# A change to a kernel

A Trainium2 kernel in Tile. Each change is traced through the code before it is run; then its result is given, and at the end why.

## The inputs

From the reference program:

~~~python
D_MODEL = 2048
BATCH = 1
SEQ = 256
DEPTH = 2
DEC_BATCH = 1
DEC_SEQ = 64
PAST_LEN = 512
CHUNK = 64
N_EVEN = (DEPTH + 1) // 2
N_ODD = DEPTH // 2
MLA_HEADS = 8
Q_RANK = 512
KV_RANK = 512
NOPE_DIM = 128
ROPE_DIM = 64
V_DIM = 128
ROPE_THETA = 10000.0
MLA_SCALE = (NOPE_DIM + ROPE_DIM) ** -0.5
MLA_QBLK = 128
MASK_NEG = -1e30
POOL_WINDOWS = (2, 4, 8, 16)
POOL_GROUPS = len(POOL_WINDOWS)
POOL_WIDTH = D_MODEL - MLA_HEADS * V_DIM
POOL_GROUP_DIM = POOL_WIDTH // POOL_GROUPS
POOL_KEEP = max(POOL_WINDOWS) - 1
IN_EVEN = Q_RANK + KV_RANK + ROPE_DIM + POOL_WIDTH
C_HEADS = 16
HEAD_F = 128
HEAD_I = D_MODEL // C_HEADS
C_FDIM = C_HEADS * HEAD_F
C_IDIM = C_HEADS * HEAD_I
IN_ODD = 2 * C_FDIM + 2 * C_IDIM
HGRN_BLK = 32
F_MIN = 1e-30
D_FF = 5632
CONV_W = 3
EPS = 1e-6
kernel_name = "mla_pool_hgrn2_convffn_stream_step"
F32 = jnp.float32
~~~

The reference program's inputs, by name, type and shape:

~~~text
x_prompt: float32 [1, 256, 2048]
x_sample: float32 [1, 64, 2048]
cache_mla_latent: float32 [1, 1, 512, 512]
cache_mla_krope: float32 [1, 1, 512, 64]
state_pool: float32 [1, 1, 15, 1024]
state_hgrn: float32 [1, 1, 16, 128, 128]
state_ffn_conv: float32 [2, 1, 2, 11264]
g_mix: float32 [2, 2048]
g_ffn: float32 [2, 2048]
g_final: float32 [2048]
w_in_a: float32 [1, 2048, 2112]
g_qa: float32 [1, 512]
w_qb: float32 [1, 512, 1536]
g_kva: float32 [1, 512]
w_uk: float32 [1, 512, 8, 128]
w_uv: float32 [1, 512, 8, 128]
w_pool: float32 [1, 4, 256, 256]
pool_scale: float32 [1, 1024]
w_out_a: float32 [1, 2048, 2048]
w_in_c: float32 [1, 2048, 8192]
lb_param: float32 [1, 2048]
g_onorm: float32 [1, 128]
w_out_c: float32 [1, 2048, 2048]
w_up: float32 [2, 2048, 11264]
conv_w: float32 [2, 3, 11264]
conv_b: float32 [2, 11264]
w_down: float32 [2, 5632, 2048]
~~~

## The kernel

This version passes the check below. Parts that the changes do not touch are left out, as marked.

~~~python
import numpy as np
import concourse.bacc as bacc
import concourse.bass as bass
import concourse.tile as tile
from concourse import mybir
from concourse.bass_utils import run_bass_kernel_spmd
F32 = mybir.dt.float32
F32R = mybir.dt.float32r
U8 = mybir.dt.uint8
AF = mybir.ActivationFunctionType
ALU = mybir.AluOpType
AX = mybir.AxisListType
P = 128
D = 2048
KD = D // P
LP, LS = 256, 64
T = LP + LS
PAST = 512
NKEY = T + PAST
DFF = 5632
MFF = DFF // P
QF = 11
NQ = MFF // QF
HEADS = 8
RD = 64
SCALE = (128 + RD) ** -0.5
CHEADS = 16
EPS = 1e-6
F_MIN = 1e-30
WINDOWS = (2, 4, 8, 16)
KEEP = 15
SUB = 8
CH = 8
RAW = 4
AHEAD = 3
NTILES = 6160
V_MIX, V_FFN, V_FIN, V_QA, V_KVA, V_PS, V_LB, V_ON, V_CNT, NV = 0, 32, 64, 80, 84, 88, 96, 112, 113, 129
LEVELS = (1, 2, 4, 8, 16, 32, 64)
class Trunk:
    def __init__(self, nc, tc, io):
        self.nc, self.tc, self.io = nc, tc, io
        self.order = []
        self.uid = 0
        self.pending = []
        self.bgs = []
        self.next_hi = self.next_lo = 0
    def name(self, s="t"):
        self.uid += 1
        return f"{s}{self.uid}"
    def psum(self):
        return self.ps.tile([P, 512], F32, tag="ps", name=self.name("ps"))
    def quad(self, dt=F32):
        return self.qp.tile([P, 4, T], dt, tag="q", name=self.name("q"))
    def tmp(self, tag, shape, dt=F32, bufs=2, pool=None):
        return (pool or self.tp).tile(shape, dt, tag=tag, bufs=bufs, name=self.name(tag))
    def load_chunk(self, c):
        if c * CH >= NTILES:
            return
        t = self.wp.tile([P, CH, P], F32, tag="raw", bufs=RAW, name=self.name("raw"))
        self.nc.sync.dma_start(t, self.io["w"][c].rearrange("p (t m) -> p t m", t=CH))
        self.raw[c] = t
    def split_hi(self, s):
        per = CH // SUB
        c, o = s // per, (s % per) * SUB
        hi = self.wp.tile([P, SUB, P], F32R, tag="whi", bufs=AHEAD + 1, name=self.name("whi"))
        self.nc.scalar.copy(hi, self.raw[c][:, o:o + SUB])
        self.whl[s] = [hi, None]
    def split_lo(self, s):
        per = CH // SUB
        c, o = s // per, (s % per) * SUB
        lo = self.wp.tile([P, SUB, P], F32R, tag="wlo", bufs=AHEAD + 1, name=self.name("wlo"))
        self.nc.vector.tensor_tensor(lo, self.raw[c][:, o:o + SUB], self.whl[s][0].bitcast(F32), op=ALU.subtract)
        self.whl[s][1] = lo
        if o + SUB == CH:
            del self.raw[c]
            self.load_chunk(c + RAW)
    def start_stream(self):
        self.raw, self.whl = {}, {}
        for c in range(RAW):
            self.load_chunk(c)
    def split_ahead(self, hi, lo):
        last = NTILES // SUB - 1
        while self.next_hi <= min(hi, last):
            self.split_hi(self.next_hi)
            self.next_hi += 1
        while self.next_lo <= min(lo, last):
            self.split_lo(self.next_lo)
            self.next_lo += 1
    def next_w(self, key, k, m):
        n = len(self.order)
        self.order.append((key, k, m))
        s, i = divmod(n, SUB)
        if i == 0:
            self.whl.pop(s - 1, None)
            self.split_ahead(s + AHEAD, s + AHEAD - 1)
        if i == 5:
            self.split_ahead(-1, s + AHEAD)
        hi, lo = self.whl[s]
        self.wpos = hi, lo, i
        return hi[:, i], lo[:, i]
    def next_w2(self, key, k, m):
        self.next_w(key, k, m)
        self.next_w(key, k, m + 1)
        hi, lo, i = self.wpos
        assert i % 2 == 1
        return tuple(t[:, i - 1:i + 1].rearrange("p a m -> p (a m)") for t in (hi, lo))
    def later(self, tiles, fn):
        self.pending.append([tiles, fn])
    def flush(self):
        while self.pending:
            todo, self.pending = self.pending, []
            for _, fn in todo:
                fn()
    def tick(self):
        for e in self.pending:
            e[0] -= 1
        due = [e for e in self.pending if e[0] <= 0]
        if due:
            self.pending = [e for e in self.pending if e[0] > 0]
            for e in due:
                e[1]()
        for e in list(self.bgs):
            e[1] -= 1
            if e[1] <= 0:
                self.step_bg(e)
    def add_bg(self, gen, delay):
        self.bgs.append([gen, delay])
    def step_bg(self, e):
        try:
            e[1] = next(e[0])
        except StopIteration:
            self.bgs.remove(e)
    def drain_bg(self):
        while self.bgs:
            self.step_bg(self.bgs[0])
    def mm(self, acc, key, k, m, xs, first, last):
        wh, wl = self.next_w(key, k, m)
        xh, xl = xs
        t = self.nc.tensor
        t.matmul(acc, wh, xh, start=first, stop=False)
        t.matmul(acc, wh, xl, start=False, stop=False)
        t.matmul(acc, wl, xh, start=False, stop=last)
        self.tick()
    def gemm(self, key, ms, ks, xs, evac, first=1, rest=1, tail=0, on_k=None, before=None):
        groups = [ms[:first]]
        i = first
        while i < len(ms):
            groups.append(ms[i:i + rest])
            i += rest
        for gi, g in enumerate(groups):
            accs = [self.psum()[:, :T] for _ in g]
            if gi == 0 and tail:
                steps = [(j, k) for j in range(len(g)) for k in ks[:-tail]]
                steps += [(j, k) for j in range(len(g)) for k in ks[-tail:]]
            else:
                steps = [(j, k) for k in ks for j in range(len(g))]
            for j, k in steps:
                if gi == 0 and on_k is not None and j == 0:
                    on_k(k)
                self.mm(accs[j], key, k, g[j], xs(k), k == ks[0], k == ks[-1])
            if gi == 0 and before is not None:
                before()
            for j, m in enumerate(g):
                evac(m, accs[j])
    def split_scaled(self, hi, lo, src, g, wait=0):
        self.nc.scalar.activation(hi, src, AF.Copy, scale=g)
        self.soon(wait, lambda: self.nc.vector.scalar_tensor_tensor(
            lo, src, g, hi.bitcast(F32), op0=ALU.mult, op1=ALU.subtract))
    def split_plain(self, hi, lo, src, wait=0):
        self.nc.scalar.copy(hi, src)
        self.soon(wait, lambda: self.nc.vector.tensor_tensor(lo, src, hi.bitcast(F32), op=ALU.subtract))
    def soon(self, wait, fn):
        if wait:
            self.later(wait, fn)
        else:
            fn()
    def new_ssq(self):
        return self.cp.tile([P, T], F32, tag="ssq", bufs=2, name=self.name("ssq"))
    def add_sq(self, ssq, src, first, wait=0):
        nc = self.nc
        if first:
            nc.scalar.activation(ssq, src, AF.Square)
        else:
            sq = self.cp.tile([P, T], F32, tag="sq", bufs=2, name=self.name("sq"))
            nc.scalar.activation(sq, src, AF.Square)
            self.soon(wait, lambda: nc.vector.tensor_add(ssq, ssq, sq))
    def std(self, ssq, n):
        p = self.psum()[:, :T]
        self.nc.tensor.matmul(p, self.ones, ssq, start=True, stop=True)
        std = self.cp.tile([P, T], F32, tag="std", bufs=1, name=self.name("std"))
        self.nc.scalar.activation(std, p, AF.Sqrt, bias=self.eps, scale=1.0 / n)
        return std
    def rstd(self, std, tag="rstd", bufs=2):
        r = self.cp.tile([P, T], F32, tag=tag, bufs=bufs, name=self.name(tag))
        self.nc.vector.reciprocal(r, std)
        return r
    def vec(self, i):
        return self.vecs[:, i:i + 1]
    def xt(self, k):
        return self.x[k // 4][:, k % 4]
    def begin_norm(self, gbase):
        self.xh = [self.quad(F32R) for _ in range(4)]
        self.xl = [self.quad(F32R) for _ in range(4)]
        self.ssq = self.new_ssq()
        self.gbase = gbase
    def prep(self, k, wait=2):
        src = self.xt(k)
        self.split_scaled(self.xh[k // 4][:, k % 4], self.xl[k // 4][:, k % 4], src, self.vec(self.gbase + k), wait)
        self.add_sq(self.ssq, src, k == 0, wait)
    def end_norm(self):
        std = self.std(self.ssq, D)
        def end():
            self.r = self.rstd(std)
        self.later(3, end)
    def spread(self, held, evac, start=4, step=4):
        self.later(start, self.end_norm)
        for i, (m, acc) in enumerate(held):
            self.later(start + 7 + step * i, lambda m=m, acc=acc: evac(m, acc))
    def xs(self, k):
        return self.xh[k // 4][:, k % 4], self.xl[k // 4][:, k % 4]
    def add_x(self, m, acc):
        self.nc.vector.tensor_add(self.xt(m), acc, self.xt(m))
    def run(self):
        nc, tc, io = self.nc, self.tc, self.io
        with (
            tc.tile_pool(name="cp", bufs=1) as self.cp,
            tc.tile_pool(name="wp", bufs=1) as self.wp,
            tc.tile_pool(name="qp", bufs=20) as self.qp,
            tc.tile_pool(name="ps", bufs=8, space=bass.MemoryType.PSUM) as self.ps,
        ):
            cp = self.cp
            self.vecs = cp.tile([P, NV], F32, name="vecs")
            nc.scalar.dma_start(self.vecs, io["vecs"])
            self.x = [self.quad() for _ in range(4)]
            nc.scalar.dma_start(self.x[0], io["x"][0])
            self.start_stream()
            for i in range(1, 4):
                nc.scalar.dma_start(self.x[i], io["x"][i])
            self.mats = cp.tile([P, 3, P], F32, name="mats")
            nc.gpsimd.dma_start(self.mats, io["mats"])
            self.ones, self.ident, self.perm = (self.mats[:, i] for i in range(3))
            self.eps = cp.tile([P, 1], F32, name="eps")
            nc.gpsimd.memset(self.eps, EPS)
            self.layer0()
            self.ffn(0, V_MIX + KD)
            self.layer1()
            self.ffn(1, None)
            self.final()
        assert len(self.order) == NTILES, len(self.order)
    def layer0(self):
        nc, tc, io = self.nc, self.tc, self.io
        with tc.tile_pool(name="l0", bufs=1) as self.tp:
            tp = self.tp
            self.latT = tp.tile([P, 4, NKEY], F32, name="latT")
            self.kpe = tp.tile([P, NKEY], F32, name="kpe")
            self.latn = tp.tile([P, 7, 512], F32, name="latn")
            self.rope = tp.tile([P, 2, T], F32, name="rope")
            for dst, src in (
                (self.rope, io["rope"]), (self.latT[:, :, T:], io["latT"]),
                (self.kpe[:, T:], io["kpe"]),
                (self.latn[LS:, 2], io["latn"][LS:, 0]), (self.latn[:, 3:], io["latn"][:, 1:]),
            ):
                nc.gpsimd.dma_start(dst, src)
            with tc.tile_pool(name="l0a", bufs=1) as self.sp:
                ys = self.project()
                self.flush()
            with tc.tile_pool(name="l0b", bufs=1) as self.sp:
                self.attention(ys)
    def project(self):
        nc, io = self.nc, self.io
        poolst = self.sp.tile([P, 8, KEEP], F32, name="poolst")
        poolout = self.sp.tile([P, 8, 2, KEEP], F32, name="poolout")
        nc.gpsimd.dma_start(poolst, io["poolst"])
        self.split_ahead(0, 0)
        self.begin_norm(V_MIX)
        for k in range(3):
            self.prep(k, 0)
        self.split_ahead(1, 1)
        def on_k(k):
            if k + 3 < KD:
                self.prep(k + 3)
        ckv = self.quad()
        st = {}
        def evac_kv(m, acc):
            if m == 0:
                st["ssq"] = self.new_ssq()
            nc.vector.tensor_tensor(ckv[:, m], acc, self.r, op=ALU.mult)
            self.add_sq(st["ssq"], ckv[:, m], m == 0, 2)
        pre = []
        self.gemm("kv", list(range(4)), list(range(KD)), self.xs, lambda m, acc: pre.append((m, acc)), first=4,
                  on_k=on_k)
        self.spread(pre, evac_kv)
        def evac_rope(m, acc):
            kr = self.tmp("kr", [P, T], bufs=1)
            nc.vector.tensor_tensor(kr, acc, self.r, op=ALU.mult)
            self.later(4, lambda: self.rotate(kr, [(self.kpe[:, :T], slice(0, P))]))
            self.later(8, lambda: nc.gpsimd.dma_start(io["o_kpe"], self.kpe[:RD, :T]))
        self.gemm("rope", [0], list(range(KD)), self.xs, evac_rope)
        def lat_std():
            st["std"] = self.std(st["ssq"], 512)
        def lat_norm():
            rkv = self.rstd(st["std"], tag="rkv", bufs=1)
            for m in range(4):
                nc.vector.scalar_tensor_tensor(
                    self.latT[:, m, :T], ckv[:, m], self.vec(V_KVA + m), rkv, op0=ALU.mult, op1=ALU.mult)
            nc.gpsimd.dma_start(io["o_lat"], self.latT[:, :, :T])
            self.lath, self.latl = self.quad(F32R), self.quad(F32R)
            nc.scalar.copy(self.lath[:, :, :LP], self.latT[:, :, :LP])
            self.later(4, lambda: nc.vector.tensor_tensor(
                self.latl[:, :, :LP], self.latT[:, :, :LP], self.lath[:, :, :LP].bitcast(F32), op=ALU.subtract))
        def lat_tr(i, n):
            p = self.psum()
            for m in range(4):
                nc.tensor.transpose(p[:, m * P:(m + 1) * P], self.latT[:, m, i * P:(i + 1) * P], self.ident)
            nc.scalar.copy(self.latn[:n, i], p[:n])
        self.later(16, lat_std)
        self.later(20, lat_norm)
        for i, n in enumerate((P, P, LS)):
            self.later(40 + 4 * i, lambda i=i, n=n: lat_tr(i, n))
        cq = self.quad()
        sq = {}
        def evac_q(m, acc):
            if m == 0:
                sq["ssq"] = self.new_ssq()
                sq["h"], sq["l"] = self.quad(F32R), self.quad(F32R)
            nc.vector.tensor_tensor(cq[:, m], acc, self.r, op=ALU.mult)
            self.add_sq(sq["ssq"], cq[:, m], m == 0, 2)
            self.split_scaled(sq["h"][:, m], sq["l"][:, m], cq[:, m], self.vec(V_QA + m), 2)
        self.gemm("q", list(range(4)), list(range(KD)), self.xs, evac_q)
        def q_std():
            sq["std"] = self.std(sq["ssq"], 512)
        def q_norm():
            self.rq = self.rstd(sq["std"], tag="rq", bufs=1)
        self.later(8, q_std)
        self.later(11, q_norm)
        self.qn = (sq["h"], sq["l"])
        ph = [self.quad(F32R) for _ in range(2)]
        pl = [self.quad(F32R) for _ in range(2)]
        NE = KEEP + LP + KEEP + LS
        def evac_z(m, acc):
            g = m // 2
            w = WINDOWS[g]
            z = self.tmp("z", [P, NE], pool=self.sp)
            nc.gpsimd.memset(z[:, :KEEP], 0.0)
            nc.gpsimd.tensor_copy(z[:, KEEP + LP:2 * KEEP + LP], poolst[:, m])
            nc.vector.tensor_tensor(z[:, KEEP:KEEP + LP], acc[:, :LP], self.r[:, :LP], op=ALU.mult)
            nc.vector.tensor_tensor(z[:, 2 * KEEP + LP:], acc[:, LP:], self.r[:, LP:], op=ALU.mult)
            nc.gpsimd.tensor_copy(poolout[:, m, 0], z[:, LP:LP + KEEP])
            nc.gpsimd.tensor_copy(poolout[:, m, 1], z[:, NE - KEEP:])
            s, h, lo = z, 1, 0
            while h < w:
                n = self.tmp("zs", [P, NE], pool=self.sp)
                nc.vector.tensor_add(n[:, lo + h:], s[:, lo + h:], s[:, lo:NE - h])
                s, lo, h = n, lo + h, 2 * h
            p = self.tmp("p", [P, T], bufs=1, pool=self.sp)
            for a, b, o in ((KEEP, LP, 0), (2 * KEEP + LP, LS, LP)):
                nc.vector.scalar_tensor_tensor(
                    p[:, o:o + b], s[:, a:a + b], 1.0 / w, z[:, a:a + b], op0=ALU.mult, op1=ALU.subtract)
            e = w - 1
            nc.vector.tensor_tensor(p[:, :e], s[:, KEEP:KEEP + e], self.vecs[:, V_CNT:V_CNT + e], op=ALU.mult)
            nc.vector.tensor_tensor(p[:, :e], p[:, :e], z[:, KEEP:KEEP + e], op=ALU.subtract)
            self.split_plain(ph[m // 4][:, m % 4], pl[m // 4][:, m % 4], p, 2)
            if m == 7:
                nc.gpsimd.dma_start(io["o_pool"], poolout)
        self.gemm("z", list(range(8)), list(range(KD)), self.xs, evac_z)
        yh = [self.quad(F32R) for _ in range(2)]
        yl = [self.quad(F32R) for _ in range(2)]
        def evac_p(m, acc):
            self.split_scaled(yh[m // 4][:, m % 4], yl[m // 4][:, m % 4], acc, self.vec(V_PS + m))
        for g in range(4):
            self.gemm(f"pool{g}", [0, 1], [0, 1],
                      lambda k, g=g: (ph[g // 2][:, (2 * g + k) % 4], pl[g // 2][:, (2 * g + k) % 4]),
                      lambda m, acc, g=g: evac_p(2 * g + m, acc))
        def ys(k):
            k -= 8
            return yh[k // 4][:, k % 4], yl[k // 4][:, k % 4]
# ... lines 377 to 385 left out
        for dst, rows in outs:
# ... lines 387 to 391 left out
    def attention(self, yp):
        nc, tc, io = self.nc, self.tc, self.io
        def pool_half(a, b, **kw):
            self.gemm("wo_a", list(range(a, b)), list(range(8, 16)), yp, self.add_x, **kw)
        pool_half(0, 6, first=2, tail=2)
# ... lines 397 to 405 left out
        pt = self.sp.tile([P, 11, P], F32, name="pt")
# ... lines 407 to 411 left out
            def evac_n(m, acc):
                q = self.tmp("qn", [P, T], pool=self.sp)
                nc.vector.tensor_tensor(q, acc, self.rq, op=ALU.mult)
                self.split_plain(qt[:, 0, m % 2], qt[:, 1, m % 2], q)
            def evac_r(m, acc):
                kr = self.tmp("kr", [P, T], bufs=1)
                nc.vector.tensor_tensor(kr, acc, self.rq, op=ALU.mult)
                b = bd[j % 2]
                self.later(5, lambda: self.rotate(
                    kr, [(b[0:64, :, 0:64], slice(0, 64)), (b[64:128, :, 64:128], slice(64, 128))]))
# ... lines 422 to 428 left out
                def evac_l(m, acc, hh=hh):
                    dst = ql[m // 2][:, m % 2, :, hh]
                    src = acc.rearrange("p (c q) -> p c q", q=64)
                    if m % 2:
                        nc.scalar.copy(dst, src)
                    else:
                        nc.vector.tensor_copy(dst, src)
# ... lines 436 to 441 left out
            def norm(u, v, o, n):
                if u == 4:
                    nc.vector.tensor_add(v[:, 4:5], v[:, 4:5], v[:, 5:6])
                nc.vector.reciprocal(v[:, 6:7], v[:, 4:5])
                nc.vector.tensor_scalar_mul(pq[:, o:o + n], pq[:, o:o + n], v[:, 6:7])
# ... lines 447 to 486 left out
        def part_e():
            oq = self.quad(F32R).rearrange("p a t -> p (a t)")[:, :1024].rearrange("p (s c) -> p s c", s=2)
            p = self.psum()
            for r in range(4):
                for kt in range(5):
                    nc.tensor.matmul(p[:, r * P:(r + 1) * P], self.latn[:, 2 + kt, r * P:(r + 1) * P],
                                     pt[:, kt if kt < 4 else 10], start=kt == 0, stop=kt == 4)
            self.split_plain(oq[:, 0], oq[:, 1], p)
            return oq.rearrange("p s (r c) -> p s r c", r=4)
# ... lines 496 to 498 left out
            def three(acc, xh, xl, w, r):
                nc.tensor.matmul(acc, xh, w[0], start=r == 0, stop=False)
                nc.tensor.matmul(acc, xl, w[0], start=False, stop=False)
                nc.tensor.matmul(acc, xh, w[1], start=False, stop=r == 3)
# ... lines 503 to 519 left out
        def part_g(j, v):
            t = self.psum()[:, :P]
            nc.tensor.transpose(t, v[:, 512:640], self.ident)
            for hh in range(2):
# ... lines 524 to 528 left out
                nc.tensor.matmul(y[:, P:], vh[1], ph[:, 8:10, hh], start=False, stop=True)
                hi, lo = yh[h // 4][:, h % 4], yl[h // 4][:, h % 4]
                self.split_plain(hi[:, LP:], lo[:, LP:], t[:, hh * LS:(hh + 1) * LS])
                self.split_plain(hi[:, :LP], lo[:, :LP], y)
        ql = part_a(0)
        pool_half(6, 10)
        pq = part_b(0, ql)
        pool_half(10, 12)
        for j in range(4):
            ql = part_a(j + 1) if j < 3 else None
            if j:
                part_g(j - 1, v)
            part_d(pq)
            if j == 0:
                pool_half(12, KD)
            if j < 3:
                pq = part_b(j + 1, ql)
            oq = part_e()
            v = part_f(j, oq)
        ys = lambda k: (yh[k // 4][:, k % 4], yl[k // 4][:, k % 4])
        accs = [self.psum()[:, :T] for _ in range(4)]
        for k in range(6):
# ... lines 551 to 553 left out
        self.begin_norm(V_FFN)
        def evac(m, acc):
            self.add_x(m, acc)
            self.prep(m)
        acc4 = self.psum()[:, :T]
        for k in range(6):
            self.mm(acc4, "wo_a", k, 4, ys(k), k == 0, False)
        for m in range(4):
            for k in (6, 7):
                self.mm(accs[m], "wo_a", k, m, ys(k), False, k == 7)
            evac(m, accs[m])
        for k in (6, 7):
            self.mm(acc4, "wo_a", k, 4, ys(k), False, k == 7)
        evac(4, acc4)
        self.gemm("wo_a", list(range(5, KD)), list(range(8)), ys, evac)
        self.flush()
    def ffn(self, l, next_g):
        nc, tc, io = self.nc, self.tc, self.io
        with tc.tile_pool(name=f"ffn{l}", bufs=1) as self.tp:
            cw = self.tp.tile([P, 2 * MFF, 6], F32, name=self.name("cw"))
            nc.gpsimd.dma_start(cw, io["conv"][l])
            cs = self.tp.tile([P, 2 * MFF, 2, 2], F32, name=self.name("cs"))
            NE = 4 + T
            held = {}
            def conv(m, acc):
                hx = self.tmp("hx", [P, NE], bufs=4)
                nc.gpsimd.memset(hx[:, 0:2], 0.0)
                nc.gpsimd.tensor_copy(hx[:, 2 + LP:4 + LP], cw[:, m, 4:6])
                nc.vector.tensor_tensor(hx[:, 2:2 + LP], acc[:, :LP], self.r[:, :LP], op=ALU.mult)
                nc.vector.tensor_tensor(hx[:, 4 + LP:], acc[:, LP:], self.r[:, LP:], op=ALU.mult)
                nc.gpsimd.tensor_copy(cs[:, m, 0], hx[:, LP:LP + 2])
                nc.gpsimd.tensor_copy(cs[:, m, 1], hx[:, NE - 2:])
                c = self.tmp("c", [P, NE - 2], bufs=4)
                nc.scalar.activation(c, hx[:, 2:], AF.Identity, bias=cw[:, m, 3:4], scale=cw[:, m, 2:3])
                return hx, c
            def taps(m, hx, c):
                nc.vector.scalar_tensor_tensor(c, hx[:, 1:NE - 1], cw[:, m, 1:2], c, op0=ALU.mult, op1=ALU.add)
                nc.vector.scalar_tensor_tensor(c, hx[:, :NE - 2], cw[:, m, 0:1], c, op0=ALU.mult, op1=ALU.add)
            def evac_up(m, acc):
                hx, c = conv(m, acc)
                def rest_a():
                    taps(m, hx, c)
                    s = self.tmp("sa", [P, NE - 2])
                    nc.scalar.activation(s, c, AF.Silu)
                    held[m] = s
                def rest_b(uh=uh, ul=ul):
                    taps(m, hx, c)
                    s = held.pop(m - MFF)
                    u = self.tmp("u", [P, T])
                    nc.vector.tensor_tensor(u[:, :LP], s[:, :LP], c[:, :LP], op=ALU.mult)
                    nc.vector.tensor_tensor(u[:, LP:], s[:, LP + 2:], c[:, LP + 2:], op=ALU.mult)
                    i = (m - MFF) % QF
                    self.split_plain(uh[i // 4][:, i % 4], ul[i // 4][:, i % 4], u, 2)
                self.later(2, rest_a if m < MFF else rest_b)
            for q in range(NQ):
                uh = [self.quad(F32R) for _ in range(3)]
                ul = [self.quad(F32R) for _ in range(3)]
                ms = [m for j in range(QF) for m in (q * QF + j, MFF + q * QF + j)]
                if q == 0:
                    pre = []
                    def hold(m, acc):
                        pre.append((m, acc))
                    self.gemm(f"up{l}", ms[:4], list(range(KD)), self.xs, hold, first=4)
                    self.spread(pre, evac_up)
                    self.gemm(f"up{l}", ms[4:], list(range(KD)), self.xs, evac_up)
                else:
                    self.gemm(f"up{l}", ms, list(range(KD)), self.xs, evac_up)
                last = q == NQ - 1
                if last:
                    nc.gpsimd.dma_start(io["o_conv"][l], cs)
                    if next_g is not None:
                        self.begin_norm(next_g)
                    else:
                        self.ssq = self.new_ssq()
                def evac_down(m, acc):
                    self.add_x(m, acc)
                    if last:
                        if next_g is not None:
                            self.prep(m)
                        else:
                            self.add_sq(self.ssq, self.xt(m), m == 0)
                us = lambda k, q=q: (uh[(k - q * QF) // 4][:, (k - q * QF) % 4],
                                     ul[(k - q * QF) // 4][:, (k - q * QF) % 4])
                self.gemm(f"down{l}", list(range(KD)), list(range(q * QF, (q + 1) * QF)), us, evac_down,
                          first=2, tail=1)
            self.flush()
    def layer1(self):
        nc, tc, io = self.nc, self.tc, self.io
        with tc.tile_pool(name="l1", bufs=1) as self.tp:
            tp = self.tp
            self.masks = tp.tile([P, 8, P], U8, name="masks")
            t = self.tmp("hs", [P, 8, P], bufs=1)
            nc.gpsimd.dma_start(t, io["masks"])
            nc.gpsimd.tensor_copy(self.masks, t)
            self.qz = tp.tile([P, 2, P], F32, name="qz")
            nc.gpsimd.memset(self.qz, 0.0)
            self.vz = tp.tile([P, 2, P], F32, name="vz")
            nc.gpsimd.memset(self.vz, 0.0)
            lbs = tp.tile([P, 4, CHEADS], F32, name="lbs")
            lb, oml = lbs[:, 0], lbs[:, 1]
            e, rs = lbs[:, 2], lbs[:, 3]
            src = self.vecs[:, V_LB:V_LB + CHEADS]
            nc.vector.tensor_sub(e, src, src)
            nc.scalar.activation(e, e, AF.Exp)
            nc.vector.reciprocal(rs, e)
# ... lines 659 to 661 left out
            nc.vector.tensor_scalar(oml, lb, -1.0, 1.0, op0=ALU.mult, op1=ALU.add)
            self.oh = [self.quad(F32R) for _ in range(4)]
            self.ol = [self.quad(F32R) for _ in range(4)]
            cur = {}
            def evac(i, acc):
                pr, kind, hh = i // 8, i % 8 // 2, i % 2
                d = cur[pr]
                n = ("hf", "hq", "hv", "hg")[kind]
                if not hh:
                    d[n] = self.tmp(n, [P, 2 * T], bufs=2 if kind < 2 else 1)
                t = d[n]
                if not hh:
                    nc.vector.tensor_tensor(t[:, :T], acc, self.r, op=ALU.mult)
                    return
                nc.vector.tensor_tensor(t[:, T + LS:], acc[:, :LP], self.r[:, :LP], op=ALU.mult)
                nc.vector.tensor_tensor(t[:, T:T + LS], acc[:, LP:], self.r[:, LP:], op=ALU.mult)
                if kind == 2:
                    return
                s = self.tmp("hs", [P, 2 * T], bufs=1)
                nc.scalar.activation(s, t, AF.Sigmoid)
                def rest_f():
                    k = d["hk"] = self.tmp("hk", [P, 2 * T], bufs=2)
                    for j in range(2):
                        h, c = 2 * pr + j, slice(j * T, (j + 1) * T)
                        nc.vector.tensor_scalar(s[:, c], s[:, c], oml[:, h:h + 1], lb[:, h:h + 1],
                                                op0=ALU.mult, op1=ALU.add)
                    nc.vector.tensor_scalar_max(t, s, F_MIN)
                    nc.vector.tensor_scalar(k, s, -1.0, 1.0, op0=ALU.mult, op1=ALU.add)
                def rest_qg():
                    nc.vector.tensor_tensor(t, t, s, op=ALU.mult)
                self.later(5, rest_qg if kind else rest_f)
            ks = list(range(KD))
            for pr in range(CHEADS // 2):
                cur[pr] = {}
                ms = [8 * pr + i for i in range(8)]
                if pr == 0:
                    pre = []
                    self.gemm("in_c", ms[:4], ks, self.xs, lambda m, acc: pre.append((m, acc)), first=4)
                    self.spread(pre, evac)
                else:
                    self.gemm("in_c", ms[:4], ks, self.xs, evac)
                self.add_bg(self.hgrn(pr, cur[pr]), 32 if pr == 0 else 11)
                self.gemm("in_c", ms[4:], ks, self.xs, evac)
            ys = lambda k: (self.oh[k // 4][:, k % 4], self.ol[k // 4][:, k % 4])
            self.gemm("wo_c", list(range(KD)), list(range(8)), ys, self.add_x)
            self.drain_bg()
            self.begin_norm(V_FFN + KD)
            def evac2(m, acc):
                self.add_x(m, acc)
                self.prep(m)
            self.gemm("wo_c", list(range(KD)), list(range(8, 16)), ys, evac2)
            self.flush()
    def hgrn(self, pr, d):
        nc, io = self.nc, self.io
        NW = 5
        q, k, f = d["hq"], d["hk"], d["hf"]
        s0 = self.tmp("s0", [P, 2, P], bufs=1)
        nc.gpsimd.dma_start(s0, io["s0"][2 * pr:2 * pr + 2].rearrange("h d v -> d h v"))
        at = self.tmp("at", [P, NW, P], bufs=1)
        nc.gpsimd.memset(at, 0.0)
        def win(t, w):
            return t[:, w * P:(w + 1) * P]
        def five(fn):
            a, b = self.psum(), self.psum()
            for w in range(NW):
                fn(a[:, w * P:(w + 1) * P] if w < 4 else b[:, :P], w)
            return a.rearrange("p (w c) -> p w c", c=P), b[:, :P].rearrange("p (w c) -> p w c", c=P)
        def level(skip=None):
            def one(o, w):
                if w != skip:
                    nc.tensor.matmul(o, win(k, w), win(q, w), start=True, stop=True)
            return five(one)
        def place(i, p, skip=None):
            spans = ((0, 4, 0), (4, 5, 1)) if skip is None else ((0, 2, 0), (3, 4, 0), (4, 5, 1))
            for a, b, j in spans:
                src = p[j][:, a:b] if j == 0 else p[j]
                nc.vector.copy_predicated(at[:, a:b], self.masks[:, i:i + 1].to_broadcast([P, b - a, P]), src)
        def turn(src, name):
            dst = self.tmp(name, [P, NW, P], bufs=1)
            a, b = five(lambda o, w: nc.tensor.transpose(o, win(src, w), self.ident))
            nc.scalar.copy(dst[:, :4], a)
            nc.scalar.copy(dst[:, 4:], b)
            return dst
        p = level()
        yield 2
# ... lines 747 to 750 left out
        for i, hb in enumerate(LEVELS):
            p = level(2 if hb == 64 else None)
            yield 2
            nb = 2 * T // (2 * hb)
            qv, kv = (t.rearrange("p (b two h) -> p b two h", two=2, h=hb) for t in (q, k))
            tv = tot.rearrange("p (b two) -> p b two", two=2)
            for a, b in ((0, 2), (3, 5)) if hb == 64 else ((0, nb),):
                qs, kl = qv[:, a:b, 1], kv[:, a:b, 0]
                nc.vector.tensor_tensor(qs, qs, tv[:, a:b, 0:1].to_broadcast([P, b - a, hb]), op=ALU.mult)
                nc.vector.tensor_tensor(kl, kl, tv[:, a:b, 1:2].to_broadcast([P, b - a, hb]), op=ALU.mult)
            nt = self.tmp(f"tot{hb}", [P, nb], bufs=1)
            nc.vector.tensor_tensor(nt, tv[:, :, 0], tv[:, :, 1], op=ALU.mult)
            place(i + 1, p, 2 if hb == 64 else None)
            if hb == 32:
                ts = nt
            tot = nt
            yield 4
        kt = turn(k, "kt")
        nc.gpsimd.tensor_copy(self.qz[:, 0, :LS], q[:, LP:T])
        nc.gpsimd.tensor_copy(self.qz[:, 1, LS:], q[:, T:T + LS])
        yield 2
        vt = turn(d["hv"], "vt")
        yield 2
        nc.gpsimd.tensor_copy(self.vz[:LS, 0], vt[:LS, 2])
        nc.gpsimd.tensor_copy(self.vz[LS:, 1], vt[LS:, 2])
        yield 4
        sa, sb = self.psum(), self.psum()
# ... lines 778 to 783 left out
        so = self.tmp("so", [P, 2, 2, P], bufs=1)
        nc.scalar.copy(s1, sa[:, :2 * P].rearrange("p (j v) -> p j v", v=P))
        yield 2
        for j in range(2):
            nc.vector.scalar_tensor_tensor(so[:, j, 0], s1[:, j], tot[:, 3 * j + 1:3 * j + 2],
                                           sa[:, (2 + j) * P:(3 + j) * P], op0=ALU.mult, op1=ALU.add)
            nc.vector.scalar_tensor_tensor(so[:, j, 1], s0[:, j], ts[:, 4 + j:5 + j],
                                           sb[:, j * P:(j + 1) * P], op0=ALU.mult, op1=ALU.add)
        nc.gpsimd.dma_start(io["o_hgrn"][2 * pr:2 * pr + 2].rearrange("h d a v -> d h a v"), so)
        yield 3
        def out(o, w):
            nc.tensor.matmul(o, at[:, w], vt[:, w], start=True, stop=w in (0, 3))
            if w in (1, 4):
                nc.tensor.matmul(o, win(q, w), s1[:, w // 3], start=False, stop=True)
            if w == 2:
                for j in range(2):
                    nc.tensor.matmul(o, self.qz[:, j], s0[:, j], start=False, stop=j == 1)
# ... lines 801 to 806 left out
        nc.vector.reduce_sum(st[:, 0, :NW], on, axis=AX.X)
        nc.scalar.activation(st[:, 1, :NW], st[:, 0, :NW], AF.Sqrt, bias=self.eps, scale=1.0 / P)
        yield 5
        nc.vector.reciprocal(st[:, 2, :NW], st[:, 1, :NW])
        for o, a, b in ((oa, 0, 4), (ob, 4, 5)):
            nc.vector.tensor_tensor(on[:, a:b], o, st[:, 2, a:b].unsqueeze(2).to_broadcast([P, b - a, P]), op=ALU.mult)
        yield 5
        ya, yb = five(lambda o, w: nc.tensor.transpose(o, on[:, w], self.ident))
        yield 2
        g = d["hg"].rearrange("p (w c) -> p w c", c=P)
        for y, a, b in ((ya, 0, 4), (yb, 4, 5)):
            nc.vector.scalar_tensor_tensor(g[:, a:b], y, self.vec(V_ON), g[:, a:b], op0=ALU.mult, op1=ALU.mult)
        g = d["hg"]
        parts = []
        for j, (c, o, n) in enumerate(((0, 0, T), (T + LS, 0, LP), (T, LP, LS))):
            h = 2 * pr + (j > 0)
            parts.append((self.oh[h // 4][:, h % 4, o:o + n], self.ol[h // 4][:, h % 4, o:o + n], g[:, c:c + n]))
        for hi, lo, src in parts:
            nc.scalar.copy(hi, src)
        yield 3
        for hi, lo, src in parts:
            nc.vector.tensor_tensor(lo, src, hi.bitcast(F32), op=ALU.subtract)
    def final(self):
        nc, io = self.nc, self.io
        r = self.rstd(self.std(self.ssq, D))
        for i in range(4):
            for j in range(4):
                nc.vector.scalar_tensor_tensor(
                    self.x[i][:, j], self.x[i][:, j], self.vec(V_FIN + 4 * i + j), r, op0=ALU.mult, op1=ALU.mult)
            nc.sync.dma_start(io["o_y"][i], self.x[i])
def constants():
    mats = np.zeros((P, 3, P), np.float32)
    mats[:, 0] = 1.0
    mats[:, 1] = np.eye(P, dtype=np.float32)
    for o in range(P):
        mats[o // 64 * 64 + (o % 64 + 32) % 64, 2, o] = 1.0
    inv = (10000.0 ** (-np.arange(0, RD, 2) / RD)).astype(np.float32)
    pos = np.concatenate([np.arange(LP), PAST + np.arange(LS)]).astype(np.float32)
    ang = (pos[:, None] * inv[None, :]).astype(np.float64)
    c, s = np.cos(ang).astype(np.float32).T, np.sin(ang).astype(np.float32).T
    rope = np.stack([np.concatenate([c, c, c, c]), np.concatenate([-s, s, -s, s])], axis=1)
    a = np.arange(P)
    masks = np.zeros((P, 8, P), np.float32)
    masks[:, 0] = np.eye(P)
    for i, hb in enumerate(LEVELS):
        sb, tb = a[:, None] // hb, a[None, :] // hb
        masks[:, i + 1] = (sb % 2 == 0) & (tb == sb + 1)
    return mats, np.ascontiguousarray(rope), masks
def columns(v):
    return np.asarray(v, np.float32).reshape(-1, P).T
def kernel(x_prompt, x_sample, cache_mla_latent, cache_mla_krope, state_pool, state_hgrn, state_ffn_conv,
           g_mix, g_ffn, g_final, w_in_a, g_qa, w_qb, g_kva, w_uk, w_uv, w_pool, pool_scale, w_out_a,
           w_in_c, lb_param, g_onorm, w_out_c, w_up, conv_w, conv_b, w_down):
    A = np.asarray
    mats, rope, masks = constants()
    xT = np.concatenate([A(x_prompt)[0], A(x_sample)[0]]).T
    cl, ck = A(cache_mla_latent)[0, 0], A(cache_mla_krope)[0, 0]
# ... lines 864 to 869 left out
    mat = {
        "q": wi[:, :512], "kv": wi[:, 512:1024], "rope": np.concatenate([wi[:, 1024:1088]] * 2, axis=1),
        "z": wi[:, 1088:],
        "qb": np.concatenate([wq[:, :, :128].reshape(512, -1), wq[:, :, 128:].reshape(512, -1)], axis=1),
# ... lines 874 to 891 left out
    ins = {
        "x": xT.reshape(4, 4, P, T).transpose(0, 2, 1, 3),
        "vecs": vecs, "mats": mats, "rope": rope, "masks": masks,
        "poolst": sp.T.reshape(8, P, KEEP).transpose(1, 0, 2),
        "latT": cl.T.reshape(4, P, PAST).transpose(1, 0, 2),
        "kpe": np.concatenate([ck.T, ck.T]),
        "latn": latn.reshape(5, P, 512).transpose(1, 0, 2),
        "conv": conv.reshape(2, 6, 2 * MFF, P).transpose(0, 3, 2, 1),
        "s0": A(state_hgrn)[0, 0],
    }
    outs = {
        "o_y": (4, P, 4, T), "o_lat": (P, 4, T), "o_kpe": (RD, T), "o_pool": (P, 8, 2, KEEP),
        "o_conv": (2, P, 2 * MFF, 2, 2), "o_hgrn": (CHEADS, P, 2, P),
    }
    nc = bacc.Bacc("TRN2", target_bir_lowering=False, num_devices=1)
    ins = {n: np.ascontiguousarray(a) for n, a in ins.items()}
    io = {n: nc.dram_tensor(n, a.shape, mybir.dt.from_np(a.dtype), kind="ExternalInput").ap() for n, a in ins.items()}
    io["w"] = nc.dram_tensor("w", (NTILES // CH, P, CH * P), F32, kind="ExternalInput").ap()
    for n, s in outs.items():
        io[n] = nc.dram_tensor(n, s, F32, kind="ExternalOutput").ap()
    with tile.TileContext(nc) as tc:
        with tc.manual_schedule():
            trunk = Trunk(nc, tc, io)
# ... lines 915 to 926 left out
    C = np.ascontiguousarray
# ... lines 928 to 935 left out
~~~

## The check

Each version is built for the chip and then run in the instruction-level simulator with its race detector on. The run must end, and the outputs must be finite and agree with the reference within bounds. A version can fail by a data race, a semaphore race, a deadlock, NaN or inf, wrong values, a read of memory that it has not written, or a refusal by the build. The simulator fills memory that was never written with NaN and refuses most reads of bytes that still belong to an earlier tile. Tile gives a tile its slot at its first write; tiles of one tag take their slots in the order in which the code first writes them, while other ready work may be reordered; a deadlock over slots is found when the kernel is built.

## Change 1, to the kernel above

~~~diff
--- before.py
+++ after.py
@@ -59,6 +59,9 @@
         t = self.wp.tile([P, CH, P], F32, tag="raw", bufs=RAW, name=self.name("raw"))
         self.nc.sync.dma_start(t, self.io["w"][c].rearrange("p (t m) -> p t m", t=CH))
         self.raw[c] = t
+    def warm(self, func):
+        t = self.cp.tile([P, 1], F32, tag="warm", bufs=1, name=self.name("warm"))
+        self.nc.scalar.activation(t, self.eps, func)
     def split_hi(self, s):
         per = CH // SUB
         c, o = s // per, (s % per) * SUB
@@ -74,10 +77,6 @@
         if o + SUB == CH:
             del self.raw[c]
             self.load_chunk(c + RAW)
-    def start_stream(self):
-        self.raw, self.whl = {}, {}
-        for c in range(RAW):
-            self.load_chunk(c)
     def split_ahead(self, hi, lo):
         last = NTILES // SUB - 1
         while self.next_hi <= min(hi, last):
@@ -212,10 +211,9 @@
         def end():
             self.r = self.rstd(std)
         self.later(3, end)
-    def spread(self, held, evac, start=4, step=4):
-        self.later(start, self.end_norm)
+    def spread(self, held, evac, start, step):
         for i, (m, acc) in enumerate(held):
-            self.later(start + 7 + step * i, lambda m=m, acc=acc: evac(m, acc))
+            self.later(start + step * i, lambda m=m, acc=acc: evac(m, acc))
     def xs(self, k):
         return self.xh[k // 4][:, k % 4], self.xl[k // 4][:, k % 4]
     def add_x(self, m, acc):
@@ -229,18 +227,29 @@
             tc.tile_pool(name="ps", bufs=8, space=bass.MemoryType.PSUM) as self.ps,
         ):
             cp = self.cp
+            self.eps = cp.tile([P, 1], F32, name="eps")
+            nc.gpsimd.memset(self.eps, EPS)
+            self.warm(AF.Sqrt)
             self.vecs = cp.tile([P, NV], F32, name="vecs")
+            self.x = [self.quad() for _ in range(4)]
+            self.raw, self.whl = {}, {}
             nc.scalar.dma_start(self.vecs, io["vecs"])
-            self.x = [self.quad() for _ in range(4)]
-            nc.scalar.dma_start(self.x[0], io["x"][0])
-            self.start_stream()
+            self.first = []
+            for i in range(2):
+                t = self.wp.tile([P, CH, P], F32, tag="raw", bufs=RAW, name=self.name("raw"))
+                src = io["w"][0].rearrange("p (t m) -> p t m", t=CH)
+                nc.sync.dma_start(t[:, :CH // 2], src[:, i * CH // 2:(i + 1) * CH // 2])
+                self.first.append(t)
+                nc.sync.dma_start(self.x[0][:, i], io["x"][0, :, i])
+            for k in range(2, 4):
+                nc.scalar.dma_start(self.x[0][:, k], io["x"][0, :, k])
             for i in range(1, 4):
+                if i < RAW - 1:
+                    self.load_chunk(i)
                 nc.scalar.dma_start(self.x[i], io["x"][i])
             self.mats = cp.tile([P, 3, P], F32, name="mats")
-            nc.gpsimd.dma_start(self.mats, io["mats"])
+            nc.sync.dma_start(self.mats, io["mats"])
             self.ones, self.ident, self.perm = (self.mats[:, i] for i in range(3))
-            self.eps = cp.tile([P, 1], F32, name="eps")
-            nc.gpsimd.memset(self.eps, EPS)
             self.layer0()
             self.ffn(0, V_MIX + KD)
             self.layer1()
@@ -255,12 +264,12 @@
             self.kpe = tp.tile([P, NKEY], F32, name="kpe")
             self.latn = tp.tile([P, 7, 512], F32, name="latn")
             self.rope = tp.tile([P, 2, T], F32, name="rope")
-            for dst, src in (
-                (self.rope, io["rope"]), (self.latT[:, :, T:], io["latT"]),
+            nc.sync.dma_start(self.rope, io["rope"])
+            self.misc = (
+                (self.latT[:, :, T:], io["latT"]),
                 (self.kpe[:, T:], io["kpe"]),
                 (self.latn[LS:, 2], io["latn"][LS:, 0]), (self.latn[:, 3:], io["latn"][:, 1:]),
-            ):
-                nc.gpsimd.dma_start(dst, src)
+            )
             with tc.tile_pool(name="l0a", bufs=1) as self.sp:
                 ys = self.project()
                 self.flush()
@@ -270,12 +279,24 @@
         nc, io = self.nc, self.io
         poolst = self.sp.tile([P, 8, KEEP], F32, name="poolst")
         poolout = self.sp.tile([P, 8, 2, KEEP], F32, name="poolout")
-        nc.gpsimd.dma_start(poolst, io["poolst"])
-        self.split_ahead(0, 0)
+        def load_misc():
+            for dst, src in (*self.misc, (poolst, io["poolst"])):
+                nc.sync.dma_start(dst, src)
+        self.later(50, load_misc)
         self.begin_norm(V_MIX)
-        for k in range(3):
+        hi = self.wp.tile([P, SUB, P], F32R, tag="whi", bufs=AHEAD + 1, name="whi_first")
+        lo = self.wp.tile([P, SUB, P], F32R, tag="wlo", bufs=AHEAD + 1, name="wlo_first")
+        self.whl[0] = [hi, lo]
+        self.next_hi = self.next_lo = 1
+        for k in range(2):
+            c = slice(k * SUB // 2, (k + 1) * SUB // 2)
+            raw = self.first[k][:, :SUB // 2]
+            nc.scalar.copy(hi[:, c], raw)
             self.prep(k, 0)
+            nc.vector.tensor_tensor(lo[:, c], raw, hi[:, c].bitcast(F32), op=ALU.subtract)
+            self.load_chunk(RAW - 1 + k)
         self.split_ahead(1, 1)
+        self.prep(2, 0)
         def on_k(k):
             if k + 3 < KD:
                 self.prep(k + 3)
@@ -289,7 +310,8 @@
         pre = []
         self.gemm("kv", list(range(4)), list(range(KD)), self.xs, lambda m, acc: pre.append((m, acc)), first=4,
                   on_k=on_k)
-        self.spread(pre, evac_kv)
+        self.later(2, self.end_norm)
+        self.spread(pre, evac_kv, 9, 4)
         def evac_rope(m, acc):
             kr = self.tmp("kr", [P, T], bufs=1)
             nc.vector.tensor_tensor(kr, acc, self.r, op=ALU.mult)
@@ -604,7 +626,7 @@
                     nc.vector.tensor_tensor(u[:, LP:], s[:, LP + 2:], c[:, LP + 2:], op=ALU.mult)
                     i = (m - MFF) % QF
                     self.split_plain(uh[i // 4][:, i % 4], ul[i // 4][:, i % 4], u, 2)
-                self.later(2, rest_a if m < MFF else rest_b)
+                self.later(3, rest_a if m < MFF else rest_b)
             for q in range(NQ):
                 uh = [self.quad(F32R) for _ in range(3)]
                 ul = [self.quad(F32R) for _ in range(3)]
@@ -613,8 +635,9 @@
                     pre = []
                     def hold(m, acc):
                         pre.append((m, acc))
+                    self.later(16, self.end_norm)
                     self.gemm(f"up{l}", ms[:4], list(range(KD)), self.xs, hold, first=4)
-                    self.spread(pre, evac_up)
+                    self.spread(pre, evac_up, 1, 6)
                     self.gemm(f"up{l}", ms[4:], list(range(KD)), self.xs, evac_up)
                 else:
                     self.gemm(f"up{l}", ms, list(range(KD)), self.xs, evac_up)
@@ -625,6 +648,7 @@
                         self.begin_norm(next_g)
                     else:
                         self.ssq = self.new_ssq()
+                        self.later(40, lambda: self.warm(AF.Sqrt))
                 def evac_down(m, acc):
                     self.add_x(m, acc)
                     if last:
@@ -696,11 +720,12 @@
                 ms = [8 * pr + i for i in range(8)]
                 if pr == 0:
                     pre = []
+                    self.later(16, self.end_norm)
                     self.gemm("in_c", ms[:4], ks, self.xs, lambda m, acc: pre.append((m, acc)), first=4)
-                    self.spread(pre, evac)
+                    self.spread(pre, evac, 1, 6)
                 else:
                     self.gemm("in_c", ms[:4], ks, self.xs, evac)
-                self.add_bg(self.hgrn(pr, cur[pr]), 32 if pr == 0 else 11)
+                self.add_bg(self.hgrn(pr, cur[pr]), 34 if pr == 0 else 11)
                 self.gemm("in_c", ms[4:], ks, self.xs, evac)
             ys = lambda k: (self.oh[k // 4][:, k % 4], self.ol[k // 4][:, k % 4])
             self.gemm("wo_c", list(range(KD)), list(range(8)), ys, self.add_x)
@@ -829,11 +854,19 @@
     def final(self):
         nc, io = self.nc, self.io
         r = self.rstd(self.std(self.ssq, D))
-        for i in range(4):
-            for j in range(4):
-                nc.vector.scalar_tensor_tensor(
-                    self.x[i][:, j], self.x[i][:, j], self.vec(V_FIN + 4 * i + j), r, op0=ALU.mult, op1=ALU.mult)
-            nc.sync.dma_start(io["o_y"][i], self.x[i])
+        for k in range(KD):
+            i, j = divmod(k, 4)
+            nc.vector.scalar_tensor_tensor(
+                self.x[i][:, j], self.x[i][:, j], self.vec(V_FIN + k), r, op0=ALU.mult, op1=ALU.mult)
+            if k == 0:
+                nc.sync.dma_start(io["o_y"][0, :, 0], self.x[0][:, 0])
+            elif k % 2 == 0:
+                eng = nc.scalar if k % 4 == 0 else nc.sync
+                for c in ((k - 1, k),) if j else ((k - 1,), (k,)):
+                    ii, jj = divmod(c[0], 4)
+                    eng.dma_start(io["o_y"][ii, :, jj:jj + len(c)], self.x[ii][:, jj:jj + len(c)])
+            elif k == KD - 1:
+                nc.sync.dma_start(io["o_y"][i, :, j], self.x[i][:, j])
 def constants():
     mats = np.zeros((P, 3, P), np.float32)
     mats[:, 0] = 1.0
~~~

### Trace

1. The hunks in order.
- `warm`: a [P,1] tile in `cp`, tag `warm`, one slot, written by a ScalarE activation of `eps`.
- `start_stream` goes. Four `raw` tiles are now two half-filled ones (`self.first`) plus chunks 1 and 2.
- `spread` no longer queues `end_norm`, and takes start and step.
- `run`: `eps` moves first, `x[0]` arrives in four DMAs, `mats` moves to sync.
- `layer0`: `rope` goes to sync, and the other loads are deferred in `self.misc`.
- `project`: `load_misc` at 50 ticks, weight block 0 split by hand, a new `prep` order, `end_norm` at 2 and evacuations from 9.
- `ffn`: taps at 3, `end_norm` at 16, spread (1,6), a warm activation at 40.
- `layer1`: `end_norm` at 16, spread (1,6), background delay 34.
- `final`: per-column scaling, output DMAs in small pieces.

2. Are both halves of weight block 0 right? For i=0, `src[:, 0:4]` goes into `t[:, :4]`; for i=1, `src[:, 4:8]` goes into the second tile's `[:, :4]`. The consumer reads `self.first[k][:, :SUB // 2]`, columns 0:4, and writes `hi[:, c]` with c = 0:4, then 4:8. `lo[:, c]` has the same spans. The unwritten columns 4:8 of each raw tile are never read, and `hi` and `lo` are complete before the first matmul.

3. Raw slots and chunk numbering. The first writes are first0, first1, chunk 1 and chunk 2, since `i < RAW - 1` admits i=1,2. That fills four slots. `load_chunk(RAW - 1 + k)` issues chunk 3 after first0's last reader in the code, then chunk 4 after first1's. `split_ahead(1, 1)` starts from `next_hi = next_lo = 1`, splits chunk 1, deletes raw[1] and loads 5. At n=0, `split_ahead(3, 2)` takes hi 2 and 3 and lo 2; `raw[2]` and `raw[3]` exist, and chunk 6 is loaded. At n=5, lo 3 loads 7. At n=8, hi 4 finds raw[4] and takes the `whi` slot of block 0, whose last matmuls were issued at n=7. No chunk is skipped or loaded twice, and raw[0] is never looked up. At the end the guard `c * CH >= NTILES` still stops at chunk 770.

4. Can the sync queue lock? Its order is first0, x column, first1, x column, chunks 1 and 2, `mats`, `rope`, chunk 3. The first DMA that needs a freed slot is chunk 3. It waits on the ScalarE copy, `prep`'s neighbours and the VectorE subtract of first0. Those need `vecs` and x column 0, issued ahead on scalar and sync. ScalarE's own queue holds only x DMAs before the copies, with fresh slots. No cycle.

5. Operands and first reads. `eps` is memset before `self.warm(AF.Sqrt)`. `t` is [P,1] fp32 in SBUF, legal for ScalarE, and nobody reads it. `self.ones` is first read in `end_norm`, after the `mats` DMA. Columns 0 to 3 of `x[0]` are each written before `prep` reads them. `prep(2, 0)` is moved after block 1, but `gemm` starts later still; at k=0 `on_k` prepares 3, so k=2 is ready. Growth in `cp` is one small padded slot.

6. Do the deferred loads arrive in code order before their readers? The kv gemm has 4*16 = 64 ticks, so `load_misc` is emitted at tick 50. `lat_tr` for i=2 reads `latT` columns 256:384, of which 320:384 come from the cache. It is registered after the rope gemm (tick 80) with delay 48, so tick 128. `poolst` is first read in `evac_z`, later again, while `l0a` is still open. `rotate` comes at tick 84 and `rope` was loaded at the start. Its body is left out, yet both named inputs are already issued. Later writes to `latT[:, :, :T]` and `latn[:64, 2]` are disjoint from the DMA regions. Every reader sits behind its writer.

7. Norm in project. The last `prep(15)` runs at on_k(12), about tick 48, and its add lands two ticks later. `end_norm` fires 2 ticks into rope, `self.r` is set at 5, and `evac_kv` runs at 9, 13, 17 and 21. `add_sq` ends at 23. `evac_rope` at 16 has `self.r`. `lat_std` fires at 32, after 23. The single `std` slot is written at 2, read at 5, then written at 32: closed.

8. Is `ssq` complete for `end_norm` at 16 inside the ffn and layer1 gemms? `attention`, `ffn` and `layer1` each end with `self.flush()`, which empties nested adds too. So `ssq` is final before tick 1. `self.r` is set at tick 19; the first evacuation is tick 65 or so. PSUM: four held banks plus one for `std`, then one bank at 0 and one at 16 of the next gemm, seven of eight even without releases. The `std` matmul has its own bank, so its start flag cannot clear an open group.

9. ffn evacuations. The order is 0, 44, 1, 45 at ticks 1, 7, 13, 19; m=2 comes at 16. Rests are at 4, 10, 16, 22 and 19. `held[0]` is set at 4, popped at 10; `held[1]` is set at 16, `held[2]` at 19, and `held[1]` popped at 22. `sa` has two slots and two live tiles. `hx` and `c` have four slots and at most three live. At a q boundary, the last rest is at 3 and its `lo` at 5, while `tail=1` puts that k at steps 21 and 22. For q=3 the i=10 tile meets the same margin. The warm call at 40 lies within 176 down ticks and has no reader.

10. layer1. Evacuations are at 1, 7, 13, 19, with i=4 at 16. `hs` has one slot: the i=1 use runs from 7 to 12, the i=3 use from 19 to 24. The generator starts at 34, after `hk` (12) and `hq` (24). `hv` is complete at 32, before its `turn`. A few of the generator's yields are left out; the printed ones total roughly 75 ticks, ending near 110, and hgrn(1) starts at 64+64+11 = 139. `hv` of pair 1 is first written at 144. No overlap is forced; the shift is two ticks.

11. `final`. k=0 sends column 0; k=2 sends 1:3 of tile 0; k=4 sends column 3 of tile 0, then column 0 of tile 1; k=8 and k=12 likewise; k=14 sends 13 and 14; k=15 sends 15. All sixteen columns go out once, each after its VectorE write, and Tile generates the DMA waits on those writes.

12. Weighing: no fault is met on any traced schedule. The riskiest new access is the half-filled raw pair. It is closed by `raw = self.first[k][:, :SUB // 2]` matching `t[:, :CH // 2]`, with `self.next_hi = self.next_lo = 1`. Residual doubt rests on SBUF space and left-out lines. The forecast is a pass.

Verdict before the run: it passes the check (chance of passing: 90 in 100).

### Result

The version passed the check.

## Why change 1 passed

A near version read memory that it had not written, or went out of bounds:

~~~text
RuntimeError: Attempt to read data for sbuf tensor hq1924_13820 (id: 1609) accessed memory that's potentially conflicting with
  - latn_102 (line 263, 
~~~

From that version to this one (the hunks that bear on the fault; 7 others are left out):

~~~diff
--- before.py
+++ after.py
@@ -215,8 +212,7 @@
             self.r = self.rstd(std)
         self.later(3, end)
-    def spread(self, held, evac, start=4, step=8):
-        self.later(start, self.end_norm)
+    def spread(self, held, evac, start, step):
         for i, (m, acc) in enumerate(held):
-            self.later(start + 7 + step * i, lambda m=m, acc=acc: evac(m, acc))
+            self.later(start + step * i, lambda m=m, acc=acc: evac(m, acc))
     def xs(self, k):
         return self.xh[k // 4][:, k % 4], self.xl[k // 4][:, k % 4]
@@ -717,9 +721,10 @@
                 if pr == 0:
                     pre = []
+                    self.later(16, self.end_norm)
                     self.gemm("in_c", ms[:4], ks, self.xs, lambda m, acc: pre.append((m, acc)), first=4)
-                    self.spread(pre, evac)
+                    self.spread(pre, evac, 1, 6)
                 else:
                     self.gemm("in_c", ms[:4], ks, self.xs, evac)
-                self.add_bg(self.hgrn(pr, cur[pr]), 32 if pr == 0 else 11)
+                self.add_bg(self.hgrn(pr, cur[pr]), 34 if pr == 0 else 11)
                 self.gemm("in_c", ms[4:], ks, self.xs, evac)
             ys = lambda k: (self.oh[k // 4][:, k % 4], self.ol[k // 4][:, k % 4])
~~~

The place where this could most easily have broken is pair 0 in layer1. The first read of `hq` in `hgrn` is `level()`, which reads `win(q, w)` over all 640 columns of `hq`, so both evacuations of `hq` must be issued before it.

In the near version `spread` used `start + 7 + step * i` with start 4 and step 8. The four held accumulators were therefore evacuated at ticks 11, 19, 27 and 35. The generator was added with delay 32. At tick 32 only `t[:, :T]` (columns 0 to 319) of `hq` existed; columns 320 to 639 came at 35 and `rest_qg` at 40. The matmuls of windows 2, 3 and 4 read unwritten columns. The message names the read of `hq1924_13820` and the leftover `latn_102`. It does not name the reader, so `level()` is the likely one.

Here `self.later(16, self.end_norm)` runs inside the gemm and sets `self.r` at 19, which lets `self.spread(pre, evac, 1, 6)` evacuate at 1, 7, 13 and 19. `rest_qg` follows at 24, and delay 34 leaves ten ticks. The base kernel was protected by step 4: evacuations at 11, 15, 19 and 23, the rest at 28, the generator at 32.

The deciding rule comes from the code and the stated check: dependencies follow the order in which the code issues accesses, so a later write cannot serve an earlier read. The near version on a chip is not run.

The trace in hindsight. The forecast was right. Step 10 decided it: "The generator starts at 34, after `hk` (12) and `hq` (24)" is the exact condition the near version broke, and the recount agrees. Step 8 supports it with `self.r` at 19.

Step 4 is false in "ScalarE's own queue holds only x DMAs before the copies": the `warm` activation and the `vecs` DMA also stand there. Neither needs a reused slot, so its finding holds.

Step 12 named the half-filled raw pair as the riskiest access, while the near version's fault lay in the layer1 timing.

Steps 6 and 10 rested partly on left-out bodies of `rotate` and `hgrn`. The pass settles for the simulator the doubts about space and about the left-out lines.

To carry over. When held evacuations or a background generator's delay are retimed, count the tick of the last evacuation and its deferred rest against the generator's first read of every column, pair 0 separately.
